# A change to a kernel

A Trainium2 kernel in Tile. Each change is traced through the code before it is run; then its result is given, and at the end why.

## The inputs

From the reference program:

~~~python
D_MODEL = 1024
BATCH = 1
SEQ = 1024
DEPTH = 1
CHUNK = 64
N_ATTN_HEADS = 8
HEAD_DIM = 64
ATTN_WIDTH = N_ATTN_HEADS * HEAD_DIM
CONV_GROUPS = 8
CONV_WIDTH_CH = 512
CONV_K = 3
Q_BLOCK = 128
FFN_HIDDEN = int(math.ceil(8 * D_MODEL / 3 / 256) * 256)
RMS_EPS = 1e-6
_COLS = [ATTN_WIDTH, ATTN_WIDTH, ATTN_WIDTH, N_ATTN_HEADS,
         CONV_WIDTH_CH, CONV_WIDTH_CH, CONV_WIDTH_CH,
         D_MODEL, D_MODEL]
IN_COLS = sum(_COLS)
_SPLITS = list(np.cumsum(_COLS)[:-1])
kernel_name = "hybrid_shortconv_fox_sandwich_block"
_drawn_inputs = setup_inputs
def setup_inputs(seed: int = 0) -> dict:
    key = jax.random.key(seed)
    ks = jax.random.split(key, 12)
    f32 = jnp.float32
    def nrm(k, shape, fan_in):
        return jax.random.normal(k, shape, f32) * (fan_in ** -0.5)
    def gain(k):
        return 1.0 + 0.05 * jax.random.normal(k, (DEPTH, D_MODEL), f32)
    return {
        "x": jax.random.normal(ks[0], (BATCH, SEQ, D_MODEL), f32),
        "norm_mix_pre": gain(ks[1]),
        "norm_mix_post": gain(ks[2]),
        "w_in": nrm(ks[3], (DEPTH, D_MODEL, IN_COLS), D_MODEL),
        "b_f": 2.0 + 0.5 * jax.random.normal(ks[4], (DEPTH, N_ATTN_HEADS), f32),
        "conv_w": nrm(ks[5], (DEPTH, CONV_K, CONV_WIDTH_CH), CONV_K),
        "w_branch": nrm(ks[6], (DEPTH, 2, ATTN_WIDTH, D_MODEL), ATTN_WIDTH),
        "w_out": nrm(ks[7], (DEPTH, D_MODEL, D_MODEL), D_MODEL),
        "norm_ffn_pre": gain(ks[8]),
        "norm_ffn_post": gain(ks[9]),
        "w_gate_up": nrm(ks[10], (DEPTH, D_MODEL, 2 * FFN_HIDDEN), D_MODEL),
        "w_down": nrm(ks[11], (DEPTH, FFN_HIDDEN, D_MODEL), FFN_HIDDEN),
    }
def setup_inputs(seed=0):
    import zlib
    import numpy as np
    out = dict(_drawn_inputs(seed))
    spreads = {}
    factors = {}
    for name, (base, spread) in spreads.items():
        noise = np.random.default_rng([zlib.crc32(name.encode()), seed]).standard_normal(out[name].shape)
        drawn = base * np.exp(spread * noise) if base else spread * noise
        out[name] = __import__('jax').numpy.asarray(drawn.astype(out[name].dtype))
    for name, factor in factors.items():
        out[name] = (out[name] * factor).astype(out[name].dtype)
    return out
~~~

## The kernel

This version passes the check below. Parts that the changes do not touch are left out, as marked.

~~~python
from collections import defaultdict, deque
from contextlib import ExitStack
from types import SimpleNamespace
import concourse.bass as bass
import concourse.tile as tile
from concourse import mybir
from concourse.masks import make_identity, make_upper_triangular
from concourse._compat import with_exitstack
F32 = mybir.dt.float32
F32R = mybir.dt.float32r
AF = mybir.ActivationFunctionType
ALU = mybir.AluOpType
PSUM = bass.MemoryType.PSUM
DRAM = bass.MemoryType.DRAM
P = 128
S = 1024
# ... lines 17 to 19 left out
NC = 512
# ... lines 21 to 35 left out
NPRE = 11
B11, B21, B22, T1, T2, T3, T4 = range(7)
A11, A12, A22, S2, S3, S4, S1 = range(7)
# ... lines 39 to 55 left out
):
    n1, n2 = slice(0, NC), slice(NC, S)
    engines = ("tensor", "vector", "scalar", "gpsimd", "sync")
    strict = [()]
    class InOrder:
        def __init__(self, name):
            self.name, self.engine = name, getattr(bass_nc, name)
        def __getattr__(self, name):
            def call(*args, **kw):
                ins = getattr(self.engine, name)(*args, **kw)
                if self.name in strict[0] and ins is not None:
# ... lines 67 to 79 left out
    def pool(name, bufs=1, side="left", space=None):
        kw = dict(name=name, bufs=bufs)
        if space is not DRAM:
            kw["reuse_waits"] = "tile"
        if space is not None:
# ... lines 85 to 92 left out
    def add(o, a, b):
        nc.vector.tensor_tensor(o, a, b, op=ALU.add)
# ... lines 95 to 102 left out
    def ahead(call, by=80):
        with tc.high_priority(offset=by):
            call()
    def copy(o, a):
        nc.scalar.activation(o, a, AF.Copy)
    def split(hi, lo, src):
        copy(hi, src)
# ... lines 110 to 116 left out
    cpool, _ = pool("const")
    stat, _ = pool("stat", 4, side="right")
    stat.tile([P, 56], F32, name="pad", bufs=1)
    dpool, _ = pool("dram", space=DRAM)
# ... lines 121 to 125 left out
    a_dram = {
        o: [dpool.tile([2, P, NC], F32, name=f"a_dram{o}{g}") for g in range(NG)]
        for o in ("A11", "A12", "A22", "S1", "S2", "S3", "S4")
    }
    pre_dram = [dpool.tile([2, P, NC], F32, name=f"pre_dram{f}") for f in range(NPRE)]
# ... lines 131 to 144 left out
    def bcast_row(row, p, by=None, **kw):
# ... lines 146 to 150 left out
    def rms_scale(ssq, rest=None, tile_=st_tile, w=1):
        return rms_finish(*rms_root(ssq, rest, tile_, w), tile_, w)
    def rms_root(ssq, rest=None, tile_=st_tile, w=1):
        va, sq = (tile_(n, w) for n in ("va", "sq"))
        eps = -0.5 * EPS if rest is None else rest[1]
        nc.vector.tensor_scalar(va, ssq, -0.5 / D, eps, op0=ALU.mult, op1=ALU.add)
        if rest is None:
            nc.scalar.activation(sq, va, AF.Sqrt, scale=-2.0)
        else:
            nc.scalar.activation(sq, ssq, AF.Sqrt, scale=1.0 / D, bias=rest[0])
# ... lines 161 to 173 left out
    def z_tile(name, dt=F32, w=S):
        return zp.tile([P, S], dt, tag="z", name=name, bufs=2)[:, :w]
# ... lines 176 to 206 left out
    for _ in range(4):
# ... lines 208 to 226 left out
    for _ in range(33):
        nc.tensor.transpose(spin[:, 0, :], ident, ident)
    def split_wv(k, halves="hl"):
        wr = wrs[k].rearrange("p (n c) -> p n c", n=2)
        if "h" in halves:
            copy(wvh[:, k], wr)
# ... lines 233 to 240 left out
    def norm_rest(st, xt, hn, rs):
        for c in (n1, n2) if st < 2 else (slice(0, D),):
# ... lines 243 to 258 left out
    def upper(st, tps):
        ss = slice(st * P, (st + 1) * P)
        ops = [tuple(t[:, :, ss] for t in b) for b in (hB11, hB21)]
        def rest():
            for q in range(2):
                copy(hraw[:, 4 * q : 4 * q + 4, ss], tps[q])
        return ops, rest
    def turn(st, hn):
# ... lines 267 to 269 left out
        if st < 4:
            ops, rest = upper(st, tps)
            for op, tp in zip(ops, tps):
                split(*op, tp)
            return ops, rest
# ... lines 275 to 280 left out
        copy(b12, tps[0])
        def rest():
            t12, t34 = (
                z_tile(n).rearrange("p (t k s) -> p t k s", t=2, k=4) for n in ("t12", "t34")
# ... lines 285 to 291 left out
        return [(b12h, b12l), bot], rest
# ... lines 293 to 307 left out
    def v_out(st, pv):
        vs = av.tile([P, VF + 8], F32, tag="vs", name="vs", bufs=2)[:, :VF]
        copy(vs.rearrange("p (n c) -> p n c", n=2), pv[:, :, :HV])
        nc.gpsimd.dma_start(v_dram[st * P : (st + 1) * P, :], vs[:, :AW])
        return lambda: add(ff[:, st, :], vs[:, AW:VF], bf)
    def v_tile(st, ops, first=None):
# ... lines 314 to 324 left out
        if first is not None:
            first()
        v_out(st, pv)()
    def high(op, tp):
        copy(op[0], tp)
    def low(op, tp):
        sub(op[1], tp, f32(op[0]))
    def norm_halves():
        xt = xq.popleft()
        hn = ap.tile([P, D], F32, tag="hn", name="hn", bufs=2)
        sa, sb, rest, neg = (st_tile(n) for n in ("ssq", "nm", "nm", "nm"))
        nc.scalar.activation(hn[:, n1], xt[:, n1], AF.Square, accum_out=sa)
        nc.vector.tensor_tensor_reduce(
            hn[:, n2], xt[:, n2], xt[:, n2], 1.0, 0.0, op0=ALU.mult, op1=ALU.add,
            accum_out=sb,
        )
        nc.vector.tensor_scalar(rest, sb, 1.0 / D, EPS, op0=ALU.mult, op1=ALU.add)
        nc.vector.tensor_scalar(neg, sb, -0.5 / D, -0.5 * EPS, op0=ALU.mult, op1=ALU.add)
        return xt, hn, rms_scale(sa, (rest, neg))
# ... lines 344 to 422 left out
    for st in range(2, ST):
        ops, rest = cur
        if st < 4:
            rest()
# ... lines 427 to 443 left out
        v_tile(st, ops, rest if st + 1 == ST else None)
        if 4 <= st < ST - 1:
            rest()
# ... lines 447 to 452 left out
    wpool, _ = pool("w")
# ... lines 454 to 457 left out
    def wtile(tag, bufs, dt=F32, shape=(P, KT, P)):
        return wpool.tile(list(shape), dt, tag=tag, name=tag, bufs=bufs)
    def raw_t():
        return wtile("raw", 3)
# ... lines 462 to 464 left out
        return wtile("lo", 3, F32R)
# ... lines 466 to 473 left out
    LO, UP = slice(0, 4), slice(4, 8)
    def prep_first(src1, there=None):
        if there is None:
# ... lines 477 to 482 left out
        return dict(A11=(h1[:, LO], l1[:, LO]), A12=(h1[:, UP], l1[:, UP])), r1
    def prep_rest(src2, r1, behind=False, keep=None):
        r2 = raw_t()
        nc.sync.dma_start(r2, kmaj(src2))
        a11, a12, a21, a22 = r1[:, LO], r1[:, UP], r2[:, LO], r2[:, UP]
        sx = wtile("sx", 1)
        s2, s3 = sx[:, LO], sx[:, UP]
        (pinned if behind else lambda call, _: call())(lambda: sub(s3, a11, a21), "vector")
        s1 = a21
        add(s1, a21, a22)
        sub(s2, s1, a11)
# ... lines 494 to 497 left out
        ops = dict(
            S2=(hx[:, LO], lx[:, LO]), S3=(hx[:, UP], lx[:, UP]),
            S1=(h2[:, LO], l2[:, LO]), A22=(h2[:, UP], l2[:, UP]),
        )
        s4 = a12 if keep == "there" else s4_t()
        sub(s4, a12, s2)
        if keep:
            return {**ops, "S4": s4, "raw": r1}
        h4, l4 = s4h_t(), s4l_t()
        split(h4, l4, s4)
        return {**ops, "S4": (h4, l4)}
# ... lines 509 to 515 left out
    def bank(psp, name):
        return psp.tile([P, NC], F32, tag="mm", name=name)
    def prod(ps, w, b, first):
        (ah, al), (bh, bl) = w, b
        kw = {} if first else dict(skip_group_check=True)
        for k in range(4):
            mm3(
                ps,
                (ah[:, k, :], al[:, k, :]),
                (bh[:, k, :], bl[:, k, :]),
                first and k == 0,
                k == 3,
                **kw,
            )
    def t_(tmp, name):
        return tmp.tile([P, NC], F32, tag=name, name=name)
    def strassen_firsts(ws, hb, psp, tmp):
        b1s = [bank(psp, "b1") for _ in ws]
        p1s = [t_(tmp, "c21") for _ in ws]
        for w, b1, p1 in zip(ws, b1s, p1s):
            prod(b1, w["A11"], hb[B11], True)
            copy(p1, b1)
        for w, b1 in zip(ws, b1s):
            prod(b1, w["A12"], hb[B21], False)
        return list(zip(b1s, p1s))
    def strassen(w, hb, psp, tmp, p1=None, mid=None):
        b1 = None
        if p1 is None:
            b1 = bank(psp, "b1")
            prod(b1, w["A11"], hb[B11], True)
            p1 = t_(tmp, "c21")
            copy(p1, b1)
        b2, b3 = bank(psp, "b2"), bank(psp, "b3")
        prod(b2, w["S2"], hb[T2], True)
        c12 = t_(tmp, "c12")
        add(c12, p1, b2)
        prod(b3, w["S1"], hb[T1], True)
        c22 = t_(tmp, "c22")
        add(c22, p1, b3)
        if b1 is not None:
            prod(b1, w["A12"], hb[B21], False)
        prod(b2, w["S3"], hb[T3], False)
        add(c22, c22, b2)
        if mid is not None:
            mid()
        prod(b3, w["S4"], hb[B22], False)
        add(c12, c12, b3)
        prod(b2, w["A22"], hb[T4], False)
        c21 = p1
        add(c21, p1, b2)
        return b1, c12, c21, c22
    class Pairs:
        def __init__(self, srcs, prep=None):
            self.srcs = deque(srcs)
            self.q = deque()
            self.prep = prep or prep_pair
        def more(self):
            if self.srcs and len(self.q) < 2:
                self.q.append(self.prep(*self.srcs.popleft()))
        def get(self, more=True):
            while more and len(self.q) < 2 and self.srcs:
                self.more()
            return self.q.popleft()
# ... lines 579 to 581 left out
    psm, psm_close = pool("psm", 6, space=PSUM)
# ... lines 583 to 590 left out
    pairs = Pairs([(wcols(a), wcols(b)) for _, _, a, b in jobs[2:]])
# ... lines 592 to 618 left out
    def forget_store(logf, pre):
        cps = bank(psm, "cps")[:, : ST * H].rearrange("p (s h) -> p s h", s=ST)
# ... lines 621 to 623 left out
        copy(cs_, cps.rearrange("p s h -> p h s"))
        return cs_
    def forget_turn(cs_):
        ctp = bank(psm, "ctp")[:, :P]
        nc.tensor.transpose(ctp[: H * ST, :], cs_.rearrange("p h s -> p (h s)"), ident)
        cT = t0_.tile([H * ST, P], F32, tag="cT", name="cT")
        copy(cT, ctp[: H * ST, :])
# ... lines 631 to 639 left out
    def k_load(j):
        kl = flat(lo_t()) if j % 2 else z_tile("kl", F32R)
        nc.sync.dma_start(f32(kl), qk_dram[j][1])
        qks[j] = [None, kl]
    def q_load(j):
        qks[j][0] = flat(raw_t()) if j else z_tile("q0")
# ... lines 646 to 648 left out
    def split_q(j, c):
        qq, (qh, ql, _, _) = qks[j][0], stacks[j]
# ... lines 651 to 654 left out
    def split_k(j, c):
        _, _, kh, kl = stacks[j]
        copy(kh[:, c], f32(kl[:, c]))
        if c.stop == S:
            return lambda: sub(kl, f32(kl), f32(kh))
    def load_v(j):
        if j:
            t = t1.tile([P, ST, P], F32, tag="v", name="v", bufs=2)
        else:
            t = z_tile("v0").rearrange("p (s c) -> p s c", c=P)
# ... lines 665 to 668 left out
    def qk(j, i):
# ... lines 670 to 672 left out
        sps = [pss.tile([P, 2, NC], F32, tag="S", name="sp", bufs=2) for _ in range(1 + wide)]
# ... lines 674 to 732 left out
    def turn_bank(t, e, half, engine, at_=None):
# ... lines 734 to 743 left out
        if at_ is None:
# ... lines 745 to 752 left out
        def drain():
            if engine == "ACT":
                copy(o, a)
# ... lines 756 to 760 left out
    NU = len(steps)
# ... lines 762 to 768 left out
    def last_pair(w):
        ma, mb = (pst.tile([P, NC], F32, tag=t, name=t) for t in ("ma", "mb"))
        def pr(ps, a, b, first):
            prod(ps, w[a], h1b[b], first)
        c21, c12, c22, c11 = (t_(pp, n) for n in ("c21", "c12", "c22", "so"))
# ... lines 774 to 777 left out
        copy(c21, ma)
        pr(mb, "A12", B21, True)
        qk_tiles(0)
        lows = split_q(0, all_), split_k(0, all_)
        add(c11, c21, mb)
# ... lines 783 to 785 left out
        pr(ma, "S2", T2, True)
        add(c12, c21, ma)
        pr(mb, "S1", T1, True)
        add(c22, c21, mb)
# ... lines 790 to 795 left out
        pr(ma, "S3", T3, False)
        add(c22, c22, ma)
        pr(mb, "S4", B22, False)
        add(c12, c12, mb)
# ... lines 800 to 806 left out
        pr(ma, "A22", T4, False)
        add(c21, c21, ma)
# ... lines 809 to 813 left out
        return c11, c12, c21, c22
# ... lines 815 to 817 left out
        for slot, (row, half) in enumerate(((k, 1), (k, 0), (4 + k, 0), (4 + k, 1))):
# ... lines 819 to 837 left out
    def wb_load(n):
        kk, c = divmod(n, 4)
        if c == 0:
            wrows[:] = [t0_.tile([P, S], F32, tag="p", name="br", bufs=2) for _ in range(2)]
# ... lines 842 to 851 left out
        first = (A12, A11, S2, S4)[c]
# ... lines 853 to 879 left out
    for ij, (kind, j, _, _) in enumerate(jobs):
        work = side.pop(ij, [])
        def mid():
            for cut, _ in work:
# ... lines 884 to 890 left out
        if ij < 2:
            if ij == 0:
# ... lines 893 to 900 left out
                for _ in range(2):
                    bank(psm, "spare")
                strict[0] = ("tensor", "scalar")
                firsts = strassen_firsts([w for w, _ in heads], h1b, psm, pp)
                strict[0] = ()
            (w, r1), (c11, p1) = heads[ij], firsts[ij]
# ... lines 907 to 909 left out
            _, c12, c21, c22 = strassen(w, h1b, psm, pp, p1, mid)
        elif ij < len(jobs) - 1:
# ... lines 912 to 914 left out
            w = pairs.get()
            if ij in (12, 13):
                cb_of(0, ij - 12)
            c11, c12, c21, c22 = strassen(w, h1b, psm, pp, None, mid)
        else:
            w = pairs.get()
# ... lines 921 to 923 left out
            c11, c12, c21, c22 = last_pair(w)
        if kind == "qk":
            so = pp.tile([P, NC], F32, tag="so", name="so")
            copy(so, c11)
            for r, c, t in ((0, n1, so), (0, n2, c12), (1, n1, c21), (1, n2, c22)):
                nc.gpsimd.dma_start(qk_dram[j][r, :, c], t)
        elif kind == "z":
            zt = z_tile("zt")
            mul(zt[:, n1], c21, c11)
            mul(zt[:, n2], c12, c22)
            zts[j] = zt
        elif kind == "gb":
            for m, parts in ((j, (c11, c12)), (j + 1, (c21, c22))):
                zt = zts.pop(m)
                for n in range(2):
# ... lines 939 to 951 left out
                    yt = ot if parts[n] is c11 else parts[n]
                    mul(yt, ot, parts[n])
                    nc.gpsimd.dma_start(ya_dram[m][:, o : o + NC], yt)
        else:
            so = c11
            strict[0] = ()
            if ij < len(jobs) - 1:
                so = pp.tile([P, NC], F32, tag="so", name="so")
                nc.scalar.activation(so, c11, AF.Sigmoid)
                for t in (c12, c21, c22):
                    nc.scalar.activation(t, t, AF.Sigmoid)
            for r, c, t in ((0, n1, so), (0, n2, c12), (1, n1, c21), (1, n2, c22)):
                nc.gpsimd.dma_start(sg_dram[j][r, :, c], t)
        for _, store in work:
# ... lines 966 to 988 left out
    def load_ya(n, m):
# ... lines 990 to 992 left out
        for x in range(2):
            nc.sync.dma_start(yr[:, x], ya_dram[m + x][:, (n1, n2)[n]])
            yas[n, m + x] = yr[:, x]
    def halve(hi, lo, src):
        copy(hi, src)
# ... lines 998 to 1001 left out
    was, sgs = {}, {}
# ... lines 1003 to 1007 left out
    def load_sg(d):
        for n, ns in enumerate((n1, n2)):
            sgs[d, n] = sg_tile()
            nc.sync.dma_start(sgs[d, n], sg_dram[d][0][:, ns])
# ... lines 1012 to 1015 left out
    def branch_a(d, n, psp, tag):
        ns = (n1, n2)[n]
        ps = psp.tile([P, NC], F32, tag=tag, name="pba")
        wh, wl = was[d]
        for k in range(4):
# ... lines 1021 to 1024 left out
            yield None if k < 3 else lambda: mul(um[:, d, ns], sgs[d, n], ps)
# ... lines 1026 to 1034 left out
    def inverse_rows(j, psp, tag, bufs=1):
# ... lines 1036 to 1051 left out
    def pv_pair(t):
        j, rows_ = steps[t]
        k0 = 0
        for i in rows_:
# ... lines 1056 to 1067 left out
            if i % 4 == 0:
                copy(
# ... lines 1070 to 1072 left out
    def divide(j, n):
        ns = (n1, n2)[n]
        mul(yb[:, j, ns], yb[:, j, ns], rbs[j][:, ns])
# ... lines 1076 to 1086 left out
    def load_wbr(o):
        if o == A12:
            h, l = (wtile("raw", 3, F32R) for _ in range(2))
        else:
            h = hi_t()
            l = kblk(z_tile("wbl", F32R)) if o in (S1, A22) else lo_t()
# ... lines 1093 to 1096 left out
    yb11, yb12 = yb[:, low_k, n2], yb[:, low_k, n1]
    yb21, yb22 = yb[:, up_k, n2], yb[:, up_k, n1]
    def cut_b11():
        tb[B11] = tuple(khalf(wtile("raw", 3, F32R)) for _ in range(2))
# ... lines 1101 to 1103 left out
    def cut_t1():
        tb[T1] = khalf(wtile("raw", 3, F32R)), khalf(wtile("sx", 1, F32R))
        return halve(*tb[T1], yb11)
# ... lines 1107 to 1111 left out
    cuts, at = defaultdict(list), defaultdict(list)
    for j, k1_, k2_, q1_, q2_ in ((1, 2, 3, 4, 5), (2, 10, 10, 10, 11), (3, 14, 15, 16, 17)):
        cuts[k1_] += [do(qk_tiles, j), do(split_k, j, n1)]
        cuts[k2_].append(do(split_k, j, n2))
        cuts[q1_].append(do(split_q, j, n1 if j == 3 else n2))
        cuts[q2_].append(do(split_q, j, n2 if j == 3 else n1))
# ... lines 1118 to 1136 left out
    for o, t in ((A11, 19), (S1, 20), (S2, 24), (S4, 25)):
# ... lines 1138 to 1144 left out
    for t in range(2, NU + 2):
        turned = None
        now = groups(t) if t < NU else ([], [])
# ... lines 1148 to 1159 left out
        def fills():
            lows.extend(f for f in (g() for g in cuts.pop(t, ())) if f)
            muls.extend(m for m in (next(fill, None) for _ in range(units.get(t, 0))) if m)
        if t == NU:
            lasts = []
            for e, engines in enumerate((("ACT", "DVE"), ("DVE", "ACT"))):
                two = pss.tile([P, 2, NC], F32, tag="S", name="tps2", bufs=2)
                lasts += [turn_bank(back, e, half, eng, two) for half, eng in enumerate(engines)]
# ... lines 1168 to 1181 left out
        for i, e in now[0]:
# ... lines 1183 to 1189 left out
        for i, e in now[0]:
# ... lines 1191 to 1195 left out
        for i, e in now[1]:
# ... lines 1197 to 1201 left out
        if t == NU - 1:
            for i, e in now[1]:
# ... lines 1204 to 1208 left out
        if t < NU - 1:
            for i, e in now[1]:
# ... lines 1211 to 1215 left out
    assert not at and not cuts and next(fill, None) is None, (at, cuts)
    pss_close()
    pst_close()
    psm, psm_close = pool("psm2", 8, space=PSUM)
# ... lines 1220 to 1232 left out
    PAIRS = ST // 2
    firsts, s3 = [None] * PAIRS, [None] * PAIRS
# ... lines 1235 to 1237 left out
    def first_ops(i, th, tl):
        a = slice(2 * i * P, (2 * i + 1) * P)
        if i % 2:
            split(th, tl, um[:, :, a])
            firsts[i] = dict(A11=(th[:, LO], tl[:, LO]), A12=(th[:, UP], tl[:, UP]))
        else:
# ... lines 1244 to 1246 left out
            for o, src, h, l in zip(("A11", "A12"), blocks(i), th, tl):
                split(h, l, src)
                firsts[i][o] = h, l
    def kept_halves(t):
        return t[:, n1], t[:, n2]
# ... lines 1252 to 1254 left out
    def sums(i, t):
        a11, a12, a21, a22 = blocks(i)
        s3[i] = t
        minus(i, t, a11, a21)
        minus(i, a21, a21, a22, ALU.add)
        minus(i, a11, a21, a11)
        minus(i, a12, a12, a11)
    wo[B11], wo[B21] = x_tile(0), x_tile(1)
    temps = wx.tile([P, 8, NC], F32, tag="x2", name="temps", bufs=1)
    p_s = [
        x for _ in range(2) for x in kept_halves(t0_.tile([P, S], F32, tag="cb", name="p_s", bufs=2))
    ]
    v_s, u_s = ([temps[:, 4 * i + u, :] for u in range(4)] for i in range(2))
    def gate(d, ns, sg=None):
        sg = sg_tile() if sg is None else sg
        nc.sync.dma_start(sg, sg_dram[d][1, :, ns])
# ... lines 1271 to 1280 left out
    def merge(d, ns, t, c, sg):
# ... lines 1282 to 1284 left out
        add(um[:, d, ns], um[:, d, ns], t)
    for _ in range(5):
        bank(psm, "spare")
    for m in branch_a(KT - 1, 0, psm, "mm"):
        pass
    for n in range(2):
        nc.scalar.activation(sgs[KT - 1, n], sgs[KT - 1, n], AF.Sigmoid)
    m()
    for m in branch_a(KT - 2, 1, psm, "mm"):
        pass
    m()
    for m in branch_a(KT - 1, 1, psm, "mm"):
        pass
    yh0, yl0 = halves_of(0)
    tb[B22], tb[T2] = ((yh0[:, k], yl0[:, k]) for k in (low_k, up_k))
    divide(3, 0)
    split(*tb[B22], yb22)
    m()
    pbanks = [psm.tile([P, NC], F32, tag="mm", name="pbp") for _ in range(4)]
    for u in range(4):
        prod_b(pbanks[u], A11, u, B11, True)
        copy(p_s[u], pbanks[u])
# ... lines 1307 to 1309 left out
        if u == 1:
            split(*tb[T2], yb22)
    early = [gate(2 * u + x, n1) for u in range(2) for x in range(2)]
    load_wbr(S3)
    load_wbr(A12)
# ... lines 1315 to 1317 left out
    tb[T3], tb[T4] = ((yh1[:, k], yl1[:, k]) for k in (low_k, up_k))
    split(*tb[T3], yb12)
    tb[B21] = tuple(
        t0_.tile([P, S], F32R, tag="p", name="b21", bufs=2).rearrange("p (k c) -> p k c", k=2)
        for _ in range(2)
    )
    split(*tb[B21], yb21)
    sub(yb21, yb21, yb22)
    split(*tb[T4], yb21)
    vbanks = [psm.tile([P, NC], F32, tag="mm", name="pbv") for _ in range(4)]
    for u in range(4):
        prod_b(vbanks[u], S1, u, T1, True)
        copy(v_s[u], vbanks[u])
    load_wbr(A22)
    late = [
        x for t in (wtile("raw", 3), wtile("sx", 1)) for x in kept_halves(flat(t))
    ]
    late = {u: [gate(2 * u + 1 - x, n2, late.pop(0)) for x in range(2)] for u in (3, 0)}
    strict[0] = ("tensor", "sync", "vector", "scalar")
    for u in range(4):
        sg2, sg1 = early[2 * u : 2 * u + 2]
        prod_b(pbanks[u], S2, u, T2, False)
        copy(u_s[u], pbanks[u])
        prod_b(vbanks[u], S4, u, B22, False)
        add(u_s[u], u_s[u], vbanks[u])
        copy(vbanks[u], p_s[u])
        merge(2 * u, n1, u_s[u], u_s[u], sg2)
        prod_b(pbanks[u], S3, u, T3, False)
# ... lines 1346 to 1351 left out
    late |= {u: [gate(2 * u + 1 - x, n2) for x in range(2)] for u in (1, 2)}
    for u in range(4):
        load_wo(B21, u)
    for u in range(4):
        prod_b(pbanks[u], A22, u, T4, False)
        copy(v_s[u], pbanks[u])
        prod_b(vbanks[u], A12, u, B21, False)
        copy(u_s[u], vbanks[u])
        for x, t in enumerate((v_s[u], u_s[u])):
            sg = late[u][x]
            merge(2 * u + 1 - x, n2, sg, t, sg)
# ... lines 1363 to 1367 left out
    for n, o in ((3, T1), (2, T2)):
# ... lines 1369 to 1376 left out
    psm, psm_close = pool("psm3", 4, space=PSUM)
# ... lines 1378 to 1380 left out
    for n, o in ((4, T3), (5, T4)):
# ... lines 1382 to 1384 left out
    for o in (T3, T4):
# ... lines 1386 to 1388 left out
    def st2(name, bufs=2):
# ... lines 1390 to 1399 left out
    for i in range(1, PAIRS):
        sums(i, ep.tile([P, 4, P], F32, name="s3") if i == 3 else sx[:, 4 * i - 4 : 4 * i])
    strict[0] = ()
    def load_xt(st):
        xt = ep.tile([P, D], F32, name="xt") if st % 3 == 2 else z_tile("xt")
# ... lines 1405 to 1408 left out
    qas, qbs = ([st2(n, PAIRS) for _ in range(PAIRS)] for n in ("qa", "qb"))
    wob = [t and both(t) for t in wo]
    b1s, b3s, c22s = {}, {}, {}
    def first(i):
        b1s[i] = pk.tile([P, NC], F32, tag="p1", name="p1")
        prod(b1s[i], firsts[i]["A11"], wob[B11], True)
        t = raw_t() if i < 3 else ep.tile([P, KT, P], F32, name="keep")
        keeps.append(flat(t))
        copy(keeps[i][:, n2], b1s[i])
    def second(i):
        q = bank(psm, "q")
        prod(q, firsts[i]["A12"], wob[B21], True)
        add(keeps[i][:, n1], keeps[i][:, n2], q)
        square(keeps[i][:, n1], qas[i][:, 0:1])
    def rest_ops(i):
# ... lines 1424 to 1429 left out
        split(hx[:, UP], lx[:, UP], s3[i])
        h4, l4 = s4h_t(), s4l_t()
        split(h4, l4, um[:, UP, a])
        return dict(
            S2=(hx[:, LO], lx[:, LO]), S3=(hx[:, UP], lx[:, UP]),
            S1=(h1[:, LO], l1[:, LO]), A22=(h1[:, UP], l1[:, UP]),
            S4=(h4, l4),
        )
    def p_s2(i):
        prod(b1s[i], rests[i]["S2"], wob[T2], False)
        copy(keeps[i][:, n2], b1s[i])
    def p_s1(i):
        b3s[i] = bank(psm, "b3")
        prod(b3s[i], rests[i]["S1"], wob[T1], True)
    def p_s3(i):
        prod(b1s[i], rests[i]["S3"], wob[T3], False)
        c22s[i] = t_(fe, "c22")
        def keep():
            copy(c22s[i], b1s[i])
# ... lines 1449 to 1451 left out
    def p_s4(i):
        prod(b3s[i], rests[i]["S4"], wob[B22], False)
        add(keeps[i][:, n2], keeps[i][:, n2], b3s[i])
        square(keeps[i][:, n2], qbs[i][:, 0:1])
    def p_a22(i):
        prod(b1s[i], rests[i]["A22"], wob[T4], False)
        square(b1s[i], qas[i][:, 1:2])
    def e_norm(i):
# ... lines 1460 to 1463 left out
        xp = [xts.popleft() for _ in range(2)]
        ssq = st2("ssq")
        for e, parts in enumerate(
            (((slice(0, D), keeps[i]),), ((n1, b1s[i]), (n2, c22s[i])))
        ):
            for ns, c in parts:
                nc.vector.scalar_tensor_tensor(
                    tt[e][:, ns], c, rs[:, e : e + 1], gpo[:, ns], op0=ALU.mult, op1=ALU.mult
# ... lines 1472 to 1484 left out
    def e_turn(i, tiles=(0, 1), halves=(0, 1)):
        for e in tiles:
            st = 2 * i + e
            ss = slice(st * P, (st + 1) * P)
            for q in halves:
                tp = psm.tile([P, 4, P], F32, tag="mm", name="tp")
# ... lines 1491 to 1497 left out
                ahead(lambda: copy(um[:, 4 * q : 4 * q + 4, ss], tp))
    for step in (first, second):
        step(0)
        step(1)
    for step in (first, second):
        step(2)
        step(3)
    wo[B22] = x_tile(0)
    wob[B22] = both(wo[B22])
    for k in range(4):
        load_wo(B22, k)
    def f_src(f):
        return wgu[:, f * P : (f + 1) * P], wgu[:, FH + f * P : FH + (f + 1) * P]
    FIRSTS = [*range(2, NPRE), 0, 1]
    begun, kept = {}, {}
    def f_begin(n, b1, p1):
        f = FIRSTS[n]
        w, _ = prep_first(f_src(f)[0])
        prod(b1, w["A11"], hb[B11], True)
        pinned(lambda: copy(p1, b1), *(("scalar",) if n >= 8 else ()))
        if f > 1:
            nc.gpsimd.dma_start(pre_dram[f][0], p1)
        begun[n] = w, b1, p1
    def f_end(n, c11):
        f = FIRSTS[n]
        w, b1, p1 = begun.pop(n)
        prod(b1, w["A12"], hb[B21], False)
        copy(c11, b1)
        if f > 1:
            nc.gpsimd.dma_start(pre_dram[f][1], c11)
        else:
            kept[f] = p1, c11
    h2b11 = x_tile(1)
    hb = [both(h2b11)]
    def half_split(b, i):
        ss = slice(2 * i * P, (2 * i + 2) * P)
        split(hb[b][0][:, :, ss], hb[b][1][:, :, ss], um[:, (LO, UP)[b], ss])
    def h2_sums(sl):
# ... lines 1536 to 1539 left out
        u, w = wtile("sx", 1), kblk(z_tile("w"))
# ... lines 1541 to 1544 left out
        for o, t in ((T2, u[:, UP]), (T1, u[:, LO]), (T3, w[:, LO]), (T4, w[:, UP])):
            split(hb[o][0][:, :, a], hb[o][1][:, :, a], t)
# ... lines 1547 to 1550 left out
    for i in range(PAIRS):
# ... lines 1552 to 1559 left out
            p_s2(i + 1)
        if i > 1:
            e_turn(i - 2, (1,), (0,))
        if i == 3:
            p_a22(i)
        if i > 1:
            e_turn(i - 2, (1,), (1,))
            half_split(B11, i - 2)
        if i == 2:
            hb.append(both(x_tile(2)))
        if i > 1:
            half_split(B21, i - 2)
        for p_ in ((p_a22, p_s4), (p_s4, p_a22), (p_s4, p_a22), (p_s4,))[i]:
            p_(i)
        e_norm(i)
    hb.append(None)
    hb += [both(x_tile(n, p)) for n, p in ((0, wx), (3, wx), (4, wy), (5, wy))]
    sx = flat(wtile("sx", 1))
    early = [sx[:, n1], sx[:, n2], t_(fe, "c22"), t_(fe, "c22")]
    def begin_early(f):
        if f == 2:
            raw_t()
        f_begin(f, pk.tile([P, NC], F32, tag="p1", name="b1"), early[f])
    def end_early(f):
        f_end(f, flat(s4_t()))
    strict[0] = ()
    begin_early(0)
    e_turn(2)
    begin_early(1)
    end_early(0)
    begin_early(2)
    end_early(1)
    begin_early(3)
    e_turn(3)
    end_early(2)
    end_early(3)
    ep_close()
    fe_close()
    psm_close()
    pk_close()
    psm, psm_close = pool("psm4", 8, space=PSUM)
    hc_pool, hc_close = pool("hc")
    fp, fp_close = pool("f", 2)
    hch = hc_pool.tile([P, 4, NC], F32R, name="hch")
    hcl = hc_pool.tile([P, 4, NC], F32R, name="hcl")
    hb[B22] = hch, hcl
    def first_tile(n, name, slot):
        f = FIRSTS[n]
        return um[:, slot, (n1, n2)[f]] if f < 2 else t_(fp, name)
    for n in range(4, NPRE + 1):
        if n < NPRE:
            f_begin(n, bank(psm, "b1"), first_tile(n, "c21", 7))
        if n > 4:
            f_end(n - 1, first_tile(n - 1, "c12", 6))
        if n < 8:
            h2_sums(n - 4)
        if n == 8:
            for sl in range(4):
                a = slice(sl * P, (sl + 1) * P)
                b = slice(NC + sl * P, NC + (sl + 1) * P)
                pinned(lambda: split(hch[:, :, a], hcl[:, :, a], um[:, UP, b]), "scalar")
    wd = wdn.rearrange("(k h p) d -> h p k d", h=2, p=P)
    def pairs_of(t):
        return flat(t).rearrange("p (a b) -> p a b", a=2)
    def y_base(k):
        return 4 * (k % 2) if k < 4 else 0
    def y_slot(f):
        return um[:, y_base(f // 2) + f % 2, :]
    def y_sums(k):
        y1, y2 = y_slot(2 * k), y_slot(2 * k + 1)
        u = um[:, y_base(k) + 2 : y_base(k) + 4, :].rearrange(
            "p a (b c) -> p (a b) c", b=2
        )
        ops = dict(A11=y1[:, n1], A12=y2[:, n1], A22=y2[:, n2])
        ops |= {f"S{n + 1}": u[:, n] for n in range(4)}
        add(ops["S1"], y1[:, n2], ops["A22"])
        sub(ops["S3"], ops["A11"], y1[:, n2])
        sub(ops["S2"], ops["S1"], ops["A11"])
        sub(ops["S4"], ops["A12"], ops["S2"])
        for o, t in ops.items():
            nc.gpsimd.dma_start(a_dram[o][k // 2][k % 2], t)
    def gated(f, ns, g, u, t=None):
        y = y_slot(f)[:, ns]
        t = y if t is None else t[:, ns]
        nc.scalar.activation(t, g, AF.Silu)
        mul(y, t, u)
    class Later:
        slots = dict(c21=4, c12=5, c22=6)
        def __init__(self):
            self.count = dict.fromkeys(self.slots, 0)
        def tile(self, shape, dt, tag, name):
            self.count[tag] += 1
            return um[:, self.slots[tag], (n1, n2)[self.count[tag] % 2]]
    first2, last2 = slice(0, 2), slice(2, 4)
    left, right = slice(0, NC // 2), slice(NC // 2, NC)
    def quarters(t):
        return {B11: t[:, first2, left], B21: t[:, last2, left], B22: t[:, last2, right]}
    def b_level():
        hh, ll = quarters(hch), quarters(hcl)
        b12 = hch[:, first2, right], hcl[:, first2, right]
        room = [um[:, s_, n].rearrange("p (a b) -> p a b", a=2) for s_ in (7, 2) for n in (n1, n2)]
        r1, r2, r3, r4 = room
        h = {o: f32(t) for o, t in hh.items()}
        l = {o: f32(t) for o, t in ll.items()}
        h12, l12 = (f32(t) for t in b12)
        t2h, t2l, t3h, t3l, t4h, t4l = (
            t2.tile([P, 2, NC // 2], F32R, name=f"t2{n}{x}") for n in range(3) for x in "hl"
        )
        sub(r1, h12, h[B11])
        sub(r3, l12, l[B11])
        add(r1, r1, r3)
        sub(r2, h[B22], r1)
        add(r2, r2, l[B22])
        split(t2h, t2l, r2)
        sub(r3, h[B22], h12)
        sub(r4, l[B22], l12)
        add(r3, r3, r4)
        split(t3h, t3l, r3)
        sub(r4, h[B21], r2)
        add(r4, r4, l[B21])
        split(t4h, t4l, r4)
        split(*b12, r1)
        ops = {o: (hh[o], ll[o]) for o in (B11, B21, B22)}
        return {**ops, T1: b12, T2: (t2h, t2l), T3: (t3h, t3l), T4: (t4h, t4l)}
    def a_level(s4, raw):
        a11, a12, a21, a22 = s4[:, first2], s4[:, last2], raw[:, 4:6], raw[:, 6:8]
        s3_ = raw[:, first2]
        h0, l0 = s4h_t(), s4l_t()
        split(h0, l0, s4)
        sub(s3_, a11, a21)
        add(a21, a21, a22)
        sub(a11, a21, a11)
        sub(a12, a12, a11)
        h1, l1 = s4h_t(), s4l_t()
        split(h1, l1, raw[:, UP])
        za, zb = (kblk(z_tile(n, F32R)) for n in ("l2a", "l2b"))
        split(za[:, LO], za[:, UP], s4)
        split(zb[:, first2], zb[:, last2], s3_)
        return dict(
            A11=(h0[:, first2], l0[:, first2]), A12=(h0[:, last2], l0[:, last2]),
            S1=(h1[:, first2], l1[:, first2]), A22=(h1[:, last2], l1[:, last2]),
            S2=(za[:, 0:2], za[:, 4:6]), S4=(za[:, 2:4], za[:, 6:8]),
            S3=(zb[:, first2], zb[:, last2]),
        )
    def prod2(ps, o, b, first=False):
        (ah, al), (bh, bl) = o, b
        for k in range(2):
            mm3(
                ps, (ah[:, k, :], al[:, k, :]), (bh[:, k, :], bl[:, k, :]),
                first and k == 0, k == 1, skip_group_check=True,
            )
    def prep_even(f):
        a, b = f_src(f)
        w, r1 = prep_first(a)
        return {**w, **prep_rest(b, r1, keep="own")}
    def prep_odd(f, even):
        a, b = f_src(f)
        w, r1 = prep_first(a)
        w |= prep_rest(b, r1, keep="there")
        return w, a_level(even["S4"], r1)
    class Block:
# ... lines 1721 to 1754 stand in the diff
        prod2(zb_[:, left], w2["A11"], hb2[B11])
        copy(tq[:, left], zb_[:, left])
        prod2(x.b3[:, left], w2["A12"], hb2[B21])
        prod2(x.b3[:, right], w2["S4"], hb2[B22])
        add(x.c12, x.c12, x.b3)
        prod2(y.b3[:, left], w2["A22"], hb2[T4])
        add(y.c12, y.c12, y.b3)
        prod2(zb_[:, left], w2["S2"], hb2[T2])
        copy(tq[:, right], zb_[:, left])
        y.a22()
        prod2(zb_[:, left], w2["S3"], hb2[T3])
        def ends():
            add(x.c12, x.c12, tq)
            for b in (x, y):
                add(b.c12[:, right], b.c12[:, right], zb_[:, right])
            for n in (left, right):
                add(y.c12[:, n], y.c12[:, n], zb_[:, left])
            x.end()
            y.end()
        return ends
    def down_first():
        ra, rb = pairs_of(raw_t()), pairs_of(raw_t())
        nc.sync.dma_start(ra, a_dram["A11"][0].rearrange("k p c -> p k c"))
        nc.sync.dma_start(rb, wd[0][:, 0:2, n1])
        ops = [(pairs_of(hi_t()), pairs_of(lo_t())) for _ in range(2)]
        split(*ops[0], ra)
        split(*ops[1], rb)
        return ops
# ... lines 1783 to 1802 stand in the diff
    t2, t2_close = pool("t2")
    later = Later()
    even = prep_even(NPRE + 1)
    g1, g2, u1_, u2 = strassen(lone, hb, psm, later)
    gated(NPRE, n1, g1, u1_)
    gated(NPRE, n2, g2, u2)
    ahead_of = {}
    for f in range(NPRE + 1, NF, 2):
        odd, w2 = prep_odd(f + 1, even)
        if f == NPRE + 1:
            hb2 = b_level()
            y_sums(NPRE // 2)
        x, y = Block(f, even), Block(f + 1, odd)
        def more():
            if f + 2 < NF:
                ahead_of["even"] = prep_even(f + 2)
            else:
                ahead_of["down"] = down_first()
        strict[0] = ("tensor",)
        ends = two_blocks(x, y, w2, more)
        strict[0] = ()
        even = ahead_of.get("even")
        if f + 2 < NF:
            ends()
            y_sums(f // 2)
    down0 = ahead_of["down"]
    t2_close()
    hc_close()
    wy_close()
    wx_close()
    yb_close()
    gp, gp_close = pool("g")
    gfo = gp.tile([P, D], F32, name="gfo")
    tl = [gp.tile([P, 2, NC], F32, name=f"tl{g}") for g in range(NG)]
    gp.tile([P, D], F32, tag="x2", name="room", bufs=4)
    gp.tile([P, 2, NC], F32, tag="graw", name="room", bufs=4)
    tk = [gp.tile([P, 2, NC], F32, name=f"tk{g}") for g in range(NG)]
    count = {"raw": 0, "ops": 1}
    SETS = TAIL
    def cut(t, g):
        return t[:, : min(2, NK - 2 * g)]
    def g_tile(tag, bufs, dt=F32):
        return gp.tile([P, 2, NC], dt, tag=tag, name=tag, bufs=bufs)
    def d_raw():
        count["raw"] += 1
        n = count["raw"]
        return pairs_of(raw_t()) if n < 3 or n % 2 else g_tile("graw", 4)
    def d_ops():
        n = count["ops"] % SETS
        count["ops"] += 1
        hi = [
            pairs_of(hi_t()) if 2 * n + x < 4 else g_tile("ghi", 2 * SETS - 4, F32R)
            for x in range(2)
        ]
        lo = [
            pairs_of(lo_t()) if 2 * n + x < 3 else g_tile("glo", 2 * SETS - 3, F32R)
            for x in range(2)
        ]
        return (hi[0], lo[0]), (hi[1], lo[1])
    def load_w(h, cols, g, t=None):
        t = cut(d_raw() if t is None else t, g)
        nc.sync.dma_start(t, wd[h][:, 2 * g : min(2 * g + 2, NK), cols])
        return t
    def moving(o, g):
        k, l = cut(tk[g], g), cut(tl[g], g)
        if o == "B11":
            load_w(0, n1, g, k)
            return k, None
        if o == "B21":
            w = load_w(1, n1, g)
            def then():
                if g == 0:
                    load_w(0, n1, g, k)
                sub(k, load_w(0, n2, g), k)
            return w, then
        if o == "T1":
            def then():
                load_w(1, n2, g, l)
                sub(k, l, k)
            return k, then
        if o == "B22":
# ... lines 1884 to 1887 left out
        if o == "T2":
            return k, lambda: sub(k, load_w(1, n1, g), k)
        return l if o == "T3" else k, None
    def prep_down(a, b, g):
# ... lines 1892 to 1900 left out
        if then is not None:
            then()
        return ha, hb_
    prods = [
        ("A11", "B11"), ("A12", "B21"), ("S1", "T1"), ("S4", "B22"),
        ("S2", "T2"), ("S3", "T3"), ("A22", "T4"),
# ... lines 1907 to 1913 left out
    def banks():
        return [bank(psm, "pd") for _ in range(4)]
# ... lines 1916 to 1943 left out
    p1, c22, c11, c12 = (quarter(s_) for s_ in (4, 6, 0, 2))
    def wide(name, w=4):
        return gp.tile([P, w], F32, name=name)
    sums = {n: wide(f"sum_{n}") for n in ("c11", "c12", "c22", "c21", "both", "rest", "neg")}
    wide("pad", 72)
    def sq_scale(o, c, key, sl):
        junk = gp.tile([P, NC], F32, tag="junk", name="junk", bufs=2)
        nc.scalar.activation(junk, c, AF.Square, accum_out=sums[key][:, sl : sl + 1])
        mul(o, c, gfo[:, n1 if key in ("c11", "c21") else n2])
# ... lines 1953 to 1956 left out
    def finish(tile_, xt, rs, parts):
        for ns, c in parts:
            nc.vector.scalar_tensor_tensor(c, c, rs, xt[:, ns], op0=ALU.mult, op1=ALU.add)
            nc.sync.dma_start(o2d[tile_ * P : (tile_ + 1) * P, ns], c)
    rs0, xts0 = [], []
    def rows_0(sl):
        if sl == 0:
            for t in range(4):
                xts0.append(load_x2(t))
                sq_scale(c12[t], c12[t], "c12", t)
            add(sums["both"], sums["c11"], sums["c12"])
            rs0.append(rms_scale(sums["both"], None, wide, 4))
        finish(sl, xts0[sl], rs0[0][:, sl : sl + 1], ((n1, c11[sl]), (n2, c12[sl])))
    xts1 = []
    def rows_1(sl):
        xts1.append(load_x2(4 + sl))
        sq_scale(c22[sl], c22[sl], "c22", sl)
        if sl == 3:
            for n, f in (("rest", 1.0), ("neg", -0.5)):
                nc.vector.tensor_scalar(
                    sums[n], sums["c22"], f / D, f * EPS, op0=ALU.mult, op1=ALU.add
                )
    def last(sl):
        sq_scale(p1[sl], xb[sl], "c21", sl)
        one = slice(sl, sl + 1)
        rs = rms_scale(sums["c21"][:, one], [sums[n][:, one] for n in ("rest", "neg")])
        finish(4 + sl, xts1[sl], rs, ((n2, c22[sl]), (n1, p1[sl])))
# ... lines 1984 to 1986 left out
    ready.extend(prep_down(*jobs_d.popleft()) for _ in range(2))
# ... lines 1988 to 1991 left out
    product(xb, True, to(p1, copy, xb))
    nc.sync.dma_start(gfo, norm_ffn_post[0].partition_broadcast(P))
    yb_ = banks()
    product(yb_, True, to(c11, add, p1, yb_))
    zb = banks()
    product(zb, True, to(c22, copy, zb))
    product(
        zb, False, to(c12, copy, zb),
        between=lambda sl: sq_scale(c11[sl], c11[sl], "c11", sl),
    )
    product(xb, False, to(c12, add, c12, xb))
    product(xb, False, to(c22, add, c22, xb), between=rows_0)
# ... lines 2004 to 2038 left out
~~~

## The check

Each version is built for the chip and then run in the instruction-level simulator with its race detector on. The run must end, and the outputs must be finite and agree with the reference within bounds. A version can fail by a data race, a semaphore race, a deadlock, NaN or inf, wrong values, a read of memory that it has not written, or a refusal by the build. The simulator fills memory that was never written with NaN and refuses most reads of bytes that still belong to an earlier tile. Tile gives a tile its slot at its first write; tiles of one tag take their slots in the order in which the code first writes them, while other ready work may be reordered; a deadlock over slots is found when the kernel is built.

## Change 1, to the kernel above

~~~diff
--- before.py
+++ after.py
@@ -1721,34 +1721,36 @@
         def __init__(self, f, w):
             self.f, self.w = f, w
         def a11(self):
-            self.b1, self.p1 = bank(psm, "b1"), t_(later, "c21")
+            self.b1, self.c11 = bank(psm, "b1"), t_(later, "c21")
             prod(self.b1, self.w["A11"], hb[B11], True)
-            copy(self.p1, self.b1)
+            copy(self.c11, self.b1)
+        def s1(self):
+            self.b3 = bank(psm, "b3")
+            prod(self.b3, self.w["S1"], hb[T1], True)
         def s2(self):
-            self.b2, self.c12 = bank(psm, "b2"), t_(later, "c12")
-            prod(self.b2, self.w["S2"], hb[T2], True)
-            add(self.c12, self.p1, self.b2)
-        def s1(self):
-            self.b3, self.c22 = bank(psm, "b3"), t_(later, "c22")
-            prod(self.b3, self.w["S1"], hb[T1], True)
-            add(self.c22, self.p1, self.b3)
+            self.c12 = t_(later, "c12")
+            prod(self.b1, self.w["S2"], hb[T2], False)
+            copy(self.c12, self.b1)
         def a12(self):
-            prod(self.b1, self.w["A12"], hb[B21], False)
+            b2 = bank(psm, "b2")
+            prod(b2, self.w["A12"], hb[B21], True)
+            add(self.c11, self.c11, b2)
         def s3(self):
-            prod(self.b2, self.w["S3"], hb[T3], False)
-            add(self.c22, self.c22, self.b2)
+            self.c22 = t_(later, "c22")
+            prod(self.b1, self.w["S3"], hb[T3], False)
+            copy(self.c22, self.b1)
+            add(self.c22, self.c22, self.b3)
         def a22(self):
-            prod(self.b2, self.w["A22"], hb[T4], False)
-            add(self.p1, self.p1, self.b2)
-            gated(self.f, n1, self.b1, self.p1)
+            prod(self.b1, self.w["A22"], hb[T4], False)
+            gated(self.f, n1, self.c11, self.b1)
         def end(self):
             gated(self.f, n2, self.c12, self.c22)
     def two_blocks(x, y, w2, more):
         tq = um[:, 7, n1]
-        for step in (x.a11, x.s2, x.s1, x.a12, x.s3):
+        for step in (x.a11, x.s1, x.s2, x.a12, x.s3):
             step()
         more()
-        for step in (y.a11, x.a22, y.s2, y.s1, y.a12, y.s3):
+        for step in (y.a11, x.a22, y.s1, y.s2, y.a12, y.s3):
             step()
         zb_ = bank(psm, "zb")
         prod2(zb_[:, right], w2["S1"], hb2[T1], True)
@@ -1783,20 +1785,43 @@
     rest = Pairs([f_src(f) for f in range(NPRE)], prep_rest_alone)
     for _ in range(2):
         rest.more()
+    class Rest:
+        def __init__(self, f):
+            self.f, self.w = f, rest.get(False)
+            if f in kept:
+                self.p1, self.g1 = kept[f]
+            else:
+                self.p1 = t_(fp, "c21")
+                nc.gpsimd.dma_start(self.p1, pre_dram[f][0])
+                self.g1 = z_tile("c11", w=NC)
+                nc.gpsimd.dma_start(self.g1, pre_dram[f][1])
+            self.b2, self.c12 = bank(psm, "b2"), t_(fp, "c12")
+            prod(self.b2, self.w["S2"], hb[T2], True)
+            add(self.c12, self.p1, self.b2)
+            copy(self.b2, self.c12)
+        def two(self):
+            self.b3, self.c22 = bank(psm, "b3"), t_(fp, "c22")
+            prod(self.b3, self.w["S1"], hb[T1], True)
+            prod(self.b2, self.w["S3"], hb[T3], False)
+            copy(self.c22, self.b2)
+            add(self.c22, self.c22, self.b3)
+        def end(self):
+            prod(self.b2, self.w["A22"], hb[T4], False)
+            prod(self.b3, self.w["S4"], hb[B22], False)
+            sgs = z_tile("sgf")
+            gated(self.f, n1, self.g1, self.b2, sgs)
+            add(self.c12, self.c12, self.b3)
+            gated(self.f, n2, self.c12, self.c22, sgs)
+    now = Rest(0)
     for f in range(NPRE):
-        if f in kept:
-            p1, g1 = kept[f]
+        now.two()
+        rest.more()
+        if f + 1 < NPRE:
+            after = Rest(f + 1)
         else:
-            p1 = t_(fp, "c21")
-            nc.gpsimd.dma_start(p1, pre_dram[f][0])
-            g1 = z_tile("c11", w=NC)
-            nc.gpsimd.dma_start(g1, pre_dram[f][1])
-        _, g2, u1_, u2 = strassen(rest.get(False), hb, psm, fp, p1, rest.more)
-        if f == NPRE - 1:
             lone = prep_pair(*f_src(NPRE))
-        sgs = z_tile("sgf")
-        gated(f, n1, g1, u1_, sgs)
-        gated(f, n2, g2, u2, sgs)
+        now.end()
+        now = after
         if f % 2:
             y_sums(f // 2)
     fp_close()
~~~

### Trace

1. The hunks in order.
   - `Block.a11`: the SBUF copy of the first product becomes `self.c11` (um slot 4).
   - `Block.s1`: takes bank `b3` and no longer writes `c22`.
   - `Block.s2`: accumulates on `b1`, then copies to `c12`.
   - `Block.a12`: a local bank `b2`, added into `c11`.
   - `Block.s3`: accumulates on `b1`, copies to `c22`, adds `b3`.
   - `Block.a22`: accumulates on `b1` and gates from `c11` and `b1`.
   - `two_blocks`: s1 now precedes s2.
   - The gate/up loop over `range(NPRE)`: class `Rest` replaces `strassen(...)`. It touches banks `b2` and `b3`, fp tags `c21`, `c12`, `c22`, and tag `z` through `z_tile("c11")` and `z_tile("sgf")`. `Rest(f + 1)` is built before `now.end()`.

2. Block values. The old code gave c12 = P1+S2T2 (+b3 later), c22 = P1+S1T1+S2T2+S3T3, c21 = P1+S2T2+S3T3+A22T4, and c11 = P1+A12B21. In the new one `b1` holds P1 after `prod(..., hb[B11], True)`. It then holds P1+S2T2, which `copy(self.c12, self.b1)` saves, and after S3 it holds P1+S2T2+S3T3. `copy(self.c22, self.b1)` and `add(self.c22, self.c22, self.b3)` give c22, with `b3` = S1T1 because the `prod2` calls on `b3` are written later. A22 then makes c21. `add(self.c11, self.c11, b2)` gives c11. The gate call `gated(self.f, n1, self.c11, self.b1)` puts c11 into Silu and c21 into the multiplication, as in `gated(NPRE, n1, g1, u1_)`. All four agree.

3. Does accumulating on `b1` after a read lose data? The Trainium skill's PSUM page says that a matmul without `first_mm` adds where the written bit is set, and that ScalarE and VectorE accesses do not change bits. The first product covers all 512 columns of `b1`, and no other group with a start flag uses that bank while it lives. The sums hold.

4. Block banks. x takes b1, b3, b2; y takes b1, b3, b2; `zb` is the seventh, out of 8 in psm4. The local b2 is freed at its add. `Later.tile` is called once per tag per block, as before. The lone product makes the counts 1 (n2), x makes 2 (n1), y makes 3 (n2), so x and y sit in different halves. `mul(y, t, u)` has one PSUM input, `b1`, with `t` in SBUF. Legal.

5. Rest values. `b2` = S2T2 and c12 = p1+S2T2. Then `copy(self.b2, self.c12)` writes that fp32 sum into PSUM with ScalarE. Does S3 add to it, or overwrite it? The bits of `b2` were set by the S2 product over all 512 columns and the ScalarE write leaves them set, so `prod(self.b2, ..., hb[T3], False)` adds. `b2` becomes P1+S2T2+S3T3, c22 adds `b3` = S1T1, and A22 gives c21. S4 on `b3` gives S1T1+S4B22, and `add(self.c12, self.c12, self.b3)` finishes c12. The order of the gate arguments matches the removed `gated(f, n1, g1, u1_, sgs)`. No wrong value arises here.

6. Rest banks and fp tags. At most b2(f), b3(f) and b2(f+1) are live: three of eight. fp has 2 buffers per tag. c12(f) and c12(f+1) overlap, filling two. c22(f+1) is written in the next `two()`, after `end(f)`. c21 is released by the add in the constructor. These fit.

7. Weights: `rest.more()` runs twice before the loop, so q = 2. Rest(0) takes one; at f=0 `rest.more()` refills, then Rest(1) takes one. At this point the S4 and A22 operands of f are still wanted by `now.end()` while f+1 is used and f+2 is prepared. The lines of `prep_rest_alone` and of the weight-tile helpers are left out in part, so the count of their slots cannot be settled on the printed lines.

8. Tag `z`. `z_tile` is `zp.tile([P, S], dt, tag="z", name=name, bufs=2)[:, :w]`, so there are two slots whatever the name or the width. The old loop wrote c11(f), then sgf(f), and finished with both before c11(f+1): two live at most. The new loop must be run by hand.

9. First trips. `f_end` puts f in `kept` only when f is not above 1, so f=0 and f=1 take `self.g1` from `kept[f]` and use no `z` tile. At f=0, Rest(1) takes none, and `end(0)` writes sgf(0). At f=1, Rest(2) takes the `else` branch: `self.g1 = z_tile("c11", w=NC)` with a DMA from `pre_dram[2][1]`. Then `end(1)` writes sgf(1). Live: c11(2) and sgf(1), two slots. sgf(1) is freed once the gates of f=1 have run, since their inputs need no further `z` slot.

10. Trip f=2. `now.two()` needs no `z` tile. `after = Rest(3)` starts its DMA into c11(3), the next first write of tag `z`. c11(2) is still unread, since its only reader is `gated(self.f, n1, self.g1, self.b2, sgs)` in `end(2)`. So c11(3) gets the slot that sgf(1) leaves. Now both slots hold c11(2) and c11(3). `now.end()` then calls `z_tile("sgf")`, whose first write is `nc.scalar.activation(t, g, AF.Silu)` with t in sgf(2) and g = c11(2).

11. Can a slot come free for sgf(2)? c11(2) is released after its last reader, which is this same Silu; it cannot finish before it has an output slot. c11(3) is released after the Silu of `end(3)`, which follows in code and which itself writes sgf(3), a later tile of the same tag. Could the scheduler write sgf(2) before c11(3)? Tiles of one tag are first written in code order, and c11(3) comes first. Could the narrower `[:, :NC]` leave the other half of the slot usable? The slice is taken after the tile is made, and each tile owns a whole slot. Three tiles are needed where two slots exist, and the wait is circular.

12. Remaining places. `now = after` on the last trip keeps the stale object, which nothing printed uses. `lone = prep_pair(*f_src(NPRE))` still runs once, at f=10. `y_sums(f // 2)` is still after `end(f)` for odd f, so both y slots are filled.

13. Weighing. The arithmetic in both halves closes, and so does the seeding of `b2`. The slot cycle at f=2 does not depend on timing: c11(2) and c11(3) hold both `z` slots, and the Silu that would release c11(2) needs a third. It should be met when the slots are allotted in the build, before any value is computed. The forecast is a deadlock over tag `z`; the unseen weight slots could only add to it.

Verdict before the run: it deadlocks (chance of passing: 4 in 100).

### Result

The version deadlocked.

~~~text
DeadlockException: Deadlock detected!
Tile sgf_7690 (needed by I-7691, InstActivation from kernel.py::65) is waiting for a slot of tag 'z' of pool 'z' (bufs=2); all of that tag's slots are held by c11_7537, c11_7648.
Tile c21_7957 (needed by I-7958, InstDMACopy from kernel.py::65) is waiting for a slot of tag 'c21' (without tag= or offset=, a tile's tag is its name) of pool 'f' (bufs=2); all of that tag's slots are held by c21_7746, c21_7857.
Tile c12_7751 (needed by I-7764, InstTensorTensor from kernel.py::65) is waiting for a slot of tag 'c12' (without tag= or offset=, a tile's tag is its name) of pool 'f' (bufs=2); all of that tag's slots are held by c12_7540, c12_7651.
Tile raw_7935 (needed by I-7936, InstDMACopy from kernel.py::65) is waiting for a slot of tag 'raw' (without tag= or offset=, a tile's tag is its name) of pool 'w' (bufs=3); all of that tag's slots are held by raw_7726, raw_7835, raw_7837.
Tile lo_7737 (needed by I-7739, InstTensorTensor from kernel.py::65) is waiting for a slot of tag 'lo' (without tag= or offset=, a tile's tag is its name) of pool 'w' (bufs=3); all of that tag's slots are held by lo_7633, lo_7637, lo_7733.
If the tiles on a line above must be live at the same time, raise bufs= for their tag or give some of them another tag.
  line 2060, in kernel: with _tile.TileContext(nc) as tc:
~~~

## Trying a fix

Steps 8 to 11 found this fault: sgf_7690, first written by the Silu of end(2), is refused a slot of tag z (bufs=2) because c11_7537, the g1 of f=2, and c11_7648, that of f=3, hold both. The f, raw and lo lines likely follow from this block.

~~~diff
--- before.py
+++ after.py
@@ -1794,6 +1794,4 @@
                 self.p1 = t_(fp, "c21")
                 nc.gpsimd.dma_start(self.p1, pre_dram[f][0])
-                self.g1 = z_tile("c11", w=NC)
-                nc.gpsimd.dma_start(self.g1, pre_dram[f][1])
             self.b2, self.c12 = bank(psm, "b2"), t_(fp, "c12")
             prod(self.b2, self.w["S2"], hb[T2], True)
@@ -1809,4 +1807,7 @@
             prod(self.b2, self.w["A22"], hb[T4], False)
             prod(self.b3, self.w["S4"], hb[B22], False)
+            if self.f not in kept:
+                self.g1 = z_tile("c11", w=NC)
+                nc.gpsimd.dma_start(self.g1, pre_dram[self.f][1])
             sgs = z_tile("sgf")
             gated(self.f, n1, self.g1, self.b2, sgs)
~~~

Tag z now sees c11(f), sgf(f), c11(f+1), sgf(f+1), so each tile follows the last use of the one two places before it, and two slots suffice. Tags c21, c12 and c22 of pool f need at most two each. The remaining risk is the weight slots: A22 of f now follows S2 of f+1. The waits on raw and lo lie in later preparations and look like consequences, but left-out lines leave some doubt. Chance of passing: 85 in 100.

The patched version passed the check.

The pass confirms that two `z` slots suffice once `g1` is made in `end`, and that the waits on pool `f`, `raw` and `lo` needed no repair of their own; the patched version was not run on a chip. The patch cures the fault. It gives up one overlap: the load of `g1` for f+1 can no longer be issued before `end(f)` has taken its `sgf` tile. The accumulation on `b1` and `b2` and the early `Rest(f + 1)` stay.

## Why change 1 failed

In `z_tile` every name shares `tag="z"` with `bufs=2`, and Tile keeps the first writes within a tag in code order. Before the change, the loop wrote c11(f) and sgf(f), and both `gated` calls preceded the next c11. No more than two of these tiles were ever wanted at once, and no tile waited for a slot whose release lay behind itself.

On a chip. The build stops while the instructions are being ordered, so no program exists and nothing reaches a chip.

The trace in hindsight. Steps 8 to 11 decided it, and they hold: they ran tag `z` through f=0, 1 and 2 and named the deadlock that the build reported.

Step 7 left the weight slots open because part of those lines is left out. The patched version keeps the same weight code and the same order of products, so `raw` and `lo` were not a fault of their own. It also keeps the `Block` accumulation on `b1` and the seeding of `b2` by `copy(self.b2, self.c12)`, which supports steps 2 to 6 in the simulator.

To carry over. When a loop is changed to build the next trip's object before the current one ends, count every tile of each shared tag across both trips, past the first trips that take another branch. A tile first written by the last reader of another tile of the same tag cannot take that tile's slot: some other slot of the tag must be free, or come free without waiting for that instruction.
